# A change to a kernel

A Trainium2 kernel in raw Bass. Each change is traced through the code before it is run; then its result is given, and at the end why.

## The inputs

From the reference program:

~~~python
D_MODEL = 2048
BATCH = 1
SEQ = 256
DEPTH = 1
MEM_LEN = 256
EPS = 1e-6
GN_EPS = 1e-5
ROPE_THETA = 10000.0
HEAD_DIM = 64
ATT_Q_HEADS = 16
ATT_KV_HEADS = 2
ATT_WIDTH = ATT_Q_HEADS * HEAD_DIM
WINDOW = 128
BLOCK = 128
RET_HEADS = 4
RET_HEAD_DIM = 256
RET_WIDTH = RET_HEADS * RET_HEAD_DIM
RET_CHUNK = 128
MIX_WIDTH = ATT_WIDTH + RET_WIDTH
ATT_KV_WIDTH = ATT_KV_HEADS * HEAD_DIM
IN_COLS = ATT_WIDTH + 2 * ATT_KV_WIDTH + 4 * RET_WIDTH
XATT_HEADS = 4
XATT_HEAD_DIM = 128
XATT_WIDTH = XATT_HEADS * XATT_HEAD_DIM
PEER_HEADS = 8
PEER_N_KEYS = 128
PEER_N_EXPERTS = PEER_N_KEYS * PEER_N_KEYS
PEER_QUERY_DIM = 256
PEER_HALF_DIM = PEER_QUERY_DIM // 2
PEER_TOPK = 16
PEER_TOKEN_BLOCK = 128
kernel_name = "hymba_swa_retnet_peer_hybrid"
_drawn_inputs = setup_inputs
def setup_inputs(seed: int = 0) -> dict:
    key = jax.random.key(seed)
    ks = jax.random.split(key, 24)
    nrm = jax.random.normal
    f32 = jnp.float32
    def gain(k, n):
        return 1.0 + 0.02 * nrm(k, (DEPTH, n), f32)
    x = nrm(ks[0], (BATCH, SEQ, D_MODEL), f32)
    mem = nrm(ks[1], (BATCH, MEM_LEN, D_MODEL), f32)
    offsets = jax.random.randint(ks[2], (BATCH, 1), 0, 4096, dtype=jnp.int32)
    positions = offsets + jnp.arange(SEQ, dtype=jnp.int32)[None, :]
    return {
        "x": x,
        "mem": mem,
        "positions": positions,
        "mix_norm_gain": gain(ks[3], D_MODEL),
        "w_in": nrm(ks[4], (DEPTH, D_MODEL, IN_COLS), f32) * D_MODEL ** -0.5,
        "att_sinks": nrm(ks[5], (DEPTH, ATT_Q_HEADS), f32),
        "att_out_gain": gain(ks[6], ATT_WIDTH),
        "ret_out_gain": gain(ks[7], RET_WIDTH),
        "w_out": nrm(ks[8], (DEPTH, MIX_WIDTH, D_MODEL), f32) * MIX_WIDTH ** -0.5,
        "cross_norm_gain": gain(ks[9], D_MODEL),
        "mem_norm_gain": gain(ks[10], D_MODEL),
        "w_xq": nrm(ks[11], (DEPTH, D_MODEL, XATT_WIDTH), f32) * D_MODEL ** -0.5,
        "w_xk": nrm(ks[12], (DEPTH, D_MODEL, XATT_WIDTH), f32) * D_MODEL ** -0.5,
        "w_xv": nrm(ks[13], (DEPTH, D_MODEL, XATT_WIDTH), f32) * D_MODEL ** -0.5,
        "w_xo": nrm(ks[14], (DEPTH, XATT_WIDTH, D_MODEL), f32) * XATT_WIDTH ** -0.5,
        "ffn_norm_gain": gain(ks[15], D_MODEL),
        "w_peer_q": nrm(ks[16], (DEPTH, D_MODEL, PEER_HEADS * PEER_QUERY_DIM), f32) * D_MODEL ** -0.5,
        "peer_sub_keys": nrm(ks[17], (DEPTH, PEER_HEADS, 2, PEER_N_KEYS, PEER_HALF_DIM), f32) * PEER_HALF_DIM ** -0.5,
        "peer_u": nrm(ks[18], (DEPTH, PEER_N_EXPERTS, D_MODEL), f32) * D_MODEL ** -0.5,
        "peer_v": nrm(ks[19], (DEPTH, PEER_N_EXPERTS, D_MODEL), f32) * (PEER_HEADS * PEER_TOPK) ** -0.5,
        "final_norm_gain": 1.0 + 0.02 * nrm(ks[20], (D_MODEL,), f32),
    }
def setup_inputs(seed=0):
    import zlib
    import numpy as np
    out = dict(_drawn_inputs(seed))
    spreads = {}
    factors = {'att_sinks': 8.0,
     'att_out_gain': 4.74,
     'ret_out_gain': 8.0,
     'cross_norm_gain': 8.0,
     'mem_norm_gain': 8.0,
     'ffn_norm_gain': 52.975,
     'final_norm_gain': 8.286}
    for name, (base, spread) in spreads.items():
        noise = np.random.default_rng([zlib.crc32(name.encode()), seed]).standard_normal(out[name].shape)
        drawn = base * np.exp(spread * noise) if base else spread * noise
        out[name] = __import__('jax').numpy.asarray(drawn.astype(out[name].dtype))
    for name, factor in factors.items():
        out[name] = (out[name] * factor).astype(out[name].dtype)
    return out
~~~

## The kernel

This version passes the check below. Parts that the changes do not touch are left out, as marked.

~~~python
from contextlib import ExitStack
import concourse.bass as bass
from concourse import mybir
F32 = mybir.dt.float32
F32R = mybir.dt.float32r
BF16 = mybir.dt.bfloat16
I32 = mybir.dt.int32
U32 = mybir.dt.uint32
ALU = mybir.AluOpType
ACT = mybir.ActivationFunctionType
AX = mybir.AxisListType.X
P = 128
T = 256
TB = T // P
D = 2048
DC = D // P
# ... lines 17 to 21 left out
PH, NK, TOPK = 8, 128, 16
HP = 2 * PH
# ... lines 24 to 26 left out
PW = 1024
RAW = 4
SPL = 3
BODY = 12
IN_TILES = [(0, 512), (512, 512), (1024, 256)] + [(QR + 512 * n, 512) for n in range(8)]
W_IN = 0
W_XK = W_IN + DC * IN_COLS // PW
# ... lines 34 to 37 left out
W_PQ = W_XO + 8
FRONT = W_PQ + 32
U0 = FRONT
V0 = U0 + 2 * NK
END = V0 + 2 * NK
assert FRONT % BODY == 0
# ... lines 44 to 52 left out
CHUNKS_PER_BODY = BODY // 2
C_TABLES, C_GATE = 48, 54
C_ONES = C_GATE - 2
TD, TS, PARTS, PD = 224, 32, 4, 512
TOK_PAIRS = TD // 2
GROUPS = P // 4
# ... lines 59 to 68 stand in the diff
ANG_AT = 8192
Y_AT = TB * IN_COLS
# ... lines 71 to 91 left out
GAIN_AT = IOTA_AT - 6 * DC
# ... lines 93 to 101 left out
ZH_AT = Y_AT + 48
# ... lines 103 to 107 left out
QPT_AT = 19456
C_FREE = QPT_AT // TD
SK_AT = QPT_AT + HP * T
S_AT = SK_AT + HP * P
assert ZL_AT + DC * T <= QPT_AT and ZH_AT >= QXT_AT + XH * T and TMP_AT + DC * T <= ZH_AT
TK_AT = S_AT + TB * HP * P
# ... lines 114 to 130 left out
def hymba_layer(nc, x, mem, x_t, mem_t, pos, gain_cols, gain_rows, w_front, w_u, w_v, sub_keys, sinks,
                ident_d, iota_d, mask_d, decay_d, zeta_d, xi_d, inv_d, u_rows, sparse_d, x2_dram, out, out_rows):
    ctx = ExitStack()
    with ctx:
        def sb(name, shape, dt=F32):
            return ctx.enter_context(nc.sbuf_tensor(name, shape, dt))
        def sem(name):
            return ctx.enter_context(nc.semaphore(name))
        in_big = ExitStack()
        in_big.enter_context(nc.sbuf_tensor("below_z", [P, ZH_AT], F32))
        zh = in_big.enter_context(nc.sbuf_tensor("zh", [P, DC, T], F32R))
        zl = in_big.enter_context(nc.sbuf_tensor("zl", [P, DC, T], F32R))
        in_big.close()
        big = sb("big", [P, BIG])
        raw = sb("raw", [P, RAW, PW])
        whi = sb("whi", [P, SPL, PW], F32R)
        wlo = sb("wlo", [P, SPL, PW], F32R)
# ... lines 148 to 150 left out
        i2_table = of_u.enter_context(nc.sbuf_tensor("i2_table", [P, T], F32))
        hot2_rows = of_u.enter_context(nc.sbuf_tensor("hot2_rows", [P, 2, 2, 2, P], F32R))
        of_u.enter_context(nc.sbuf_tensor("hot_skew", [P, 16], F32))
        hot1_row = of_u.enter_context(nc.sbuf_tensor("hot1_row", [P, 2, P], F32R))
        of_u.close()
        gate_hi = sb("gate_hi", [P, 2, T], F32R)
# ... lines 157 to 164 stand in the diff
        ps = ctx.enter_context(nc.psum_tensor("ps", [P, 8, 512], F32))
        i1_table = ps[:, 3, 0:T]
        x2_inverse = ps[:, 2, 0:T]
        parts_table = ps[:, 6, :].rearrange("p (a b) -> p a b", a=2)
        def at(off, *dims):
            n = 1
            for d in dims:
                n *= d
            v = big[:, off:off + n]
            if len(dims) == 2:
                v = v.rearrange("p (a b) -> p a b", a=dims[0])
            if len(dims) == 3:
                v = v.rearrange("p (a b c) -> p a b c", a=dims[0], b=dims[1])
            if len(dims) == 4:
                v = v.rearrange("p (a b c d) -> p a b c d", a=dims[0], b=dims[1], c=dims[2])
            return v
# ... lines 181 to 208 left out
        XT = at(XT_AT, DC, T)
        MEMT = at(MEMT_AT, DC, T)
        GAIN = at(GAIN_AT, 6, DC)
# ... lines 212 to 216 left out
        TMP = at(TMP_AT, DC, T)
# ... lines 218 to 224 left out
        S = at(S_AT, TB * PH, 2 * NK)
        W = at(0, NK, TD)
# ... lines 227 to 229 left out
        PICK_GATE, PICK_R = at(PICK_AT + 2 * P, P), at(PICK_AT + 3 * P, 1)
        SUMS, WEIGHTS = at(PICK_AT, P), at(PICK_AT + P, P)
        IDX = [at(IDX_AT + k * P, P) for k in range(2)]
        X_S, X_GAINED, GAIN_S, LAST_GAIN_S = (at(TK_AT + k * PD, PD) for k in range(4))
        GATHERED = [gather_low[:, 0], gather_low[:, 1]] + [x2_back[:, k, :].rearrange("p (a b) -> p a b", a=4) for k in range(2)]
        v_rows = w_v.rearrange("k p (h w) -> (k p h) w", h=2)
        SQ, OUT = at(0, DC, TD), at(DC * TD, DC, TD)
        COPY = at(2 * DC * TD, 4, 2 * TD)
        LAST_VAR, LAST_ROOT, LAST_R, LAST_T = (at(10240 + k * TD, TD) for k in range(4))
        LAST_ONES = at(12288, P)
        raw_in = [sem(f"raw_in{i}") for i in range(RAW)]
        hi_done = sem("hi_done")
        lo_done = sem("lo_done")
        lo_v_done = sem("lo_v_done")
        used = sem("used")
# ... lines 245 to 250 left out
        row_in = [sem(f"row_in{i}") for i in range(4)]
        picks, rows_taken, residual_in = sem("picks"), sem("rows_taken"), sem("residual_in")
# ... lines 253 to 259 stand in the diff
        diag_ready, rb_ready, rb_out, rescaled = sem("diag_ready"), sem("rb_ready"), sem("rb_out"), sem("rescaled")
        xT_ready, xh_ready, xl_ready = sem("xT_ready"), sem("xh_ready"), sem("xl_ready")
# ... lines 262 to 276 left out
        gelu_done, act_taken = sem("gelu_done"), sem("act_taken")
        hot1, hot2, gate_mat, gated = sem("hot1"), sem("hot2"), sem("gate_mat"), sem("gated")
        joined_parts = sem("joined_parts")
# ... lines 280 to 290 left out
        block = ctx.enter_context(nc.Block())
        @block.sync
        def _(sp):
            def load(n0, j, source, split=lo_done):
                sp.wait_ge(split, n0 + (j - RAW + 1))
                sp.dma_start(raw[:, j % RAW, :], source).then_inc(raw_in[j % RAW], 16)
            for j in range(RAW):
                sp.dma_start(raw[:, j, :], w_front[j]).then_inc(raw_in[j], 16)
# ... lines 299 to 304 left out
            for j in range(RAW, BODY):
                load(0, j, w_front[j])
                if j - RAW < len(constants):
                    dst, src, arrived = constants[j - RAW]
                    sp.dma_start(dst, src).then_inc(arrived, 16)
# ... lines 310 to 333 stand in the diff
            for j in range(rest, 2 * NK):
                load(V0 - POOL_END, j, w_v[j], lo_v_done)
            sp.wait_ge(sparse_out, 1)
            sp.dma_start(out_rows, X_GAINED).then_inc(out_done, 16)
            for k in range(4):
                sp.wait_ge(y_out, k + 1)
                sp.dma_start(out[:, 4 * k:4 * k + 4, :], OUT[:, 4 * k:4 * k + 4, :]).then_inc(out_done, 16)
            sp.wait_ge(out_done, 80)
        @block.gpsimd
        def _(pool):
            def rest_of(n0, j):
# ... lines 345 to 358 stand in the diff
                    pool.wait_ge(residual_in, 1)
                if n >= 4:
# ... lines 361 to 366 left out
            pool.wait_ge(used, V0)
# ... lines 368 to 372 left out
        def _(act):
# ... lines 374 to 377 left out
            def load_rows(k):
                tb, cols = k // 2, slice(k % 2 * 1024, (k % 2 + 1) * 1024)
                act.dma_start(Y[:, tb, cols], x[0, tb * P:(tb + 1) * P, cols]).then_inc(x_in[tb], 16)
            def load_memory_rows(k):
                tb, cols = k // 2, slice(k % 2 * 1024, (k % 2 + 1) * 1024)
                act.dma_start(at(MEM_AT, TB, D)[:, tb, cols], mem[0, tb * P:(tb + 1) * P, cols]).then_inc(mem_in[tb], 16)
# ... lines 384 to 389 left out
            def root(n, var, to, cols):
                act.wait_ge(var_ready, n)
                nc.scalar.activation(stats[:, to:to + cols], stats[:, var:var + cols], ACT.Sqrt).then_inc(root_ready, 1)
            def high(j, n0=0):
                act.wait_ge(raw_in[j % RAW], (n0 + (j // RAW * RAW + RAW)) * (16 // RAW))
                if not (isinstance(n0, int) and n0 + j < SPL):
                    act.wait_ge(used, n0 + (j - SPL + 1))
                nc.scalar.activation(whi[:, j % SPL, :], raw[:, j % RAW, :], ACT.Copy).then_inc(hi_done, 1)
            def split_high(v, b):
# ... lines 399 to 401 left out
                elif v != A_X2:
                    act.wait_ge(used, freed_by[v] + b + 1)
# ... lines 404 to 411 left out
            def normed_high(q):
                act.wait_ge(used, freed_by[A_NORMED] + 1)
                act.wait_ge(rescaled, q + 1)
                m = slice(q * DC // NORM_STEPS, (q + 1) * DC // NORM_STEPS)
                nc.scalar.activation(xh[:, m, :], TMP[:, m, :], ACT.Copy).then_inc(xh_ready, 1)
            def split_heads(h):
                act.wait_ge(x_oT, h + 1)
                nc.scalar.activation(xh[:, DC - XH + h, :], ps[:, HEAD_BANK[h], 0:T], ACT.Copy).then_inc(xh_ready, 1)
# ... lines 420 to 450 left out
            def gates(k):
                t = 9 + k
                act.wait_ge(used, TILE_END[t])
# ... lines 454 to 474 left out
            def store_x2(tb):
                act.wait_ge(tile_out, N_XO)
                act.dma_start(x2_dram[tb * P:(tb + 1) * P, :], X1[:, tb, :]).then_inc(x2_out, 16)
            do = {"x": lambda b: split_high(A_X, b), "mem": lambda b: split_high(A_MEM, b),
# ... lines 479 to 489 left out
                  "load_memory": load_memory, "gates": gates, "load_x": load_x,
                  "load_keys": load_keys, "cross_exps": cross_exps, "store_x2": store_x2}
            for j in range(U0):
                high(j)
# ... lines 494 to 501 stand in the diff
                high(j, U0)
                for what, k in ACT_POINTS.get(U0 + j, ()):
# ... lines 504 to 533 stand in the diff
                nc.scalar.activation(whi[:, (V0 + j) % SPL, :], raw[:, j % RAW, :], ACT.Copy).then_inc(hi_done, 1)
            def gated_high(k0, k):
# ... lines 536 to 548 stand in the diff
                if j == 4:
                    act.wait_ge(act_taken, NK)
# ... lines 551 to 553 left out
                for p in range(PARTS):
                    part, cols = slice(p * TS, (p + 1) * TS), slice(p * PD, (p + 1) * PD)
                    if j == 3:
                        act.dma_start(X_S[part, :], x2_dram[TD:T, cols]).then_inc(x_s_in, 16)
                    if j == 6:
                        act.dma_start(GAIN_S[part, :], gain_rows[0, cols].partition_broadcast(TS)).then_inc(gain_s_in, 16)
                    if j == 9:
                        act.dma_start(LAST_GAIN_S[part, :], gain_rows[1, cols].partition_broadcast(TS)).then_inc(last_gain_s_in, 16)
                if j % 2 == 0:
                    gated_high(0, j // 2)
            with act.Fori(1, FOLD_BODY) as i:
                for j in range(BODY):
                    high_v(i * BODY, j)
                    if j % 2 == 0:
                        gated_high(i * CHUNKS_PER_BODY, j // 2)
            for j in range(BODY):
                high_v(FOLD_BODY * BODY, j)
                if j % 2 == 0:
                    gated_high(FOLD_BODY * CHUNKS_PER_BODY, j // 2)
                if j == 2:
                    act.wait_ge(folded, 1)
                    nc.scalar.activation(WEIGHTS.rearrange("p (a b) -> p a b", a=2), ps[:, 0:2, 2 * TD:512], ACT.Gelu,
# ... lines 576 to 601 left out
        def _(dve):
            n = [0]
            def step(ins):
                n[0] += 1
                ins.then_inc(dve_step, 1)
                dve.wait_ge(dve_step, n[0])
# ... lines 608 to 704 left out
            def in_tile(t):
                c0, w = IN_TILES[t]
                dve.wait_ge(used, TILE_END[t])
# ... lines 708 to 830 left out
            def memory_keys(_):
                dve.wait_ge(used, W_XK + 8)
# ... lines 833 to 841 left out
            def out_tile(first, t, pieces, banks, other):
                dve.wait_ge(used, first + pieces * (t + 1))
                cols = slice(512 * t, 512 * t + 512)
                nc.vector.tensor_tensor(X1[:, :, cols], ps[:, banks:banks + 2, :], other[:, :, cols], ALU.add).then_inc(tile_out, 1)
# ... lines 846 to 858 left out
            dve.wait_ge(used, W_XQ + 8)
# ... lines 860 to 884 left out
            for h in range(XH):
                dve.wait_ge(xh_ready, A_O + h + 1)
                m = DC - XH + h
                nc.vector.tensor_tensor(xl[:, m, :], ps[:, HEAD_BANK[h], 0:T], xh[:, m, :], ALU.subtract).then_inc(xl_ready, 1)
# ... lines 889 to 901 left out
            def query_tile(t):
                dve.wait_ge(used, W_PQ + 8 * t + 8)
# ... lines 904 to 906 left out
            def quarter(q):
                return slice(q * DC // NORM_STEPS, (q + 1) * DC // NORM_STEPS)
            def joined(q):
                step(nc.vector.tensor_tensor(TMP[:, quarter(q), :], zh[:, quarter(q), :], zl[:, quarter(q), :], ALU.add))
            def normed(q):
                m = quarter(q)
                nc.vector.tensor_tensor(TMP[:, m, :], TMP[:, m, :], x2_inverse.unsqueeze(1).broadcast_to([P, DC // NORM_STEPS, T]),
                                        ALU.mult).then_inc(rescaled, 1)
            def normed_low(q):
                dve.wait_ge(xh_ready, A_NORMED + q + 1)
                m = quarter(q)
                nc.vector.tensor_tensor(xl[:, m, :], TMP[:, m, :], xh[:, m, :], ALU.subtract).then_inc(xl_ready, 1)
# ... lines 919 to 928 left out
            normed_low(2)
# ... lines 930 to 942 stand in the diff
                v = at(o, *dims)
# ... lines 944 to 953 left out
            where = small(ROWS, TOPK).bitcast(U32)
# ... lines 955 to 965 stand in the diff
                for half in (slice(0, 8), slice(8, 16)):
# ... lines 967 to 971 left out
                    if half.start == 0:
                        step(ins)
# ... lines 974 to 981 stand in the diff
                                                  v[:, r, 1, :].unsqueeze(1).broadcast_to([P, TOPK, TOPK]), ALU.add)
                step(ins)
                for half in (slice(0, 8), slice(8, 16)):
                    for r in pair:
                        ins = nc.vector.max(GE[:, r, half], cand[:, r - r0, :])
                    step(ins)
                    for r in pair:
                        ins = nc.vector.max_index(where[:, r, half], GE[:, r, half], cand[:, r - r0, :])
                    step(ins)
                    if half.start == 0:
# ... lines 992 to 999 stand in the diff
            ixf = at(QPT_AT, ROWS, 2, TOPK)
# ... lines 1001 to 1009 left out
            for p in range(2):
                for h in range(2):
                    some = slice(h * slots, (h + 1) * slots)
                    step(nc.vector.tensor_tensor(oh, iota[:, 0:TOPK].unsqueeze(1).broadcast_to([P, slots, TOPK]),
                                                 abf[:, p, some].unsqueeze(2).broadcast_to([P, slots, TOPK]), ALU.is_equal))
                    oh4 = oh.rearrange("p (r s) k -> p r s k", s=TOPK)
# ... lines 1016 to 1028 stand in the diff
            high = hot2_rows[:, 0].rearrange("p a b c -> p (a b c)")[:, 0:T]
            step(nc.vector.tensor_copy(rest, ps[:, 5, 0:T]))
            step(nc.vector.tensor_copy(high, rest))
            nc.vector.tensor_copy(parts_table[:, 0, :], high)
            step(nc.vector.tensor_tensor(parts_table[:, 1, :], rest, high, ALU.subtract))
# ... lines 1034 to 1038 left out
                ins = nc.vector.tensor_scalar(IDX[k], IDX[k], float(rows), None, ALU.mult)
            step(ins)
# ... lines 1041 to 1048 stand in the diff
                    parts = parts_table[:, :, t].broadcast_to([P, 2, P])
                    ins = nc.vector.scalar_tensor_tensor(hot2_rows[:, q, m], iota[:, :].unsqueeze(1).broadcast_to([P, 2, P]),
                                                         i2_table[:, t], parts, ALU.is_equal, ALU.mult)
                ins.then_inc(hot2, 1)
            def hot_i1(g):
                nc.vector.tensor_tensor(hot1_row[:, :, :], iota[:, :].unsqueeze(1).broadcast_to([P, 2, P]),
                                        i1_table[:, bass.ds(g * 2, 2)].unsqueeze(2).broadcast_to([P, 2, P]),
                                        ALU.is_equal).then_inc(hot1, 1)
            def take_chunk(k0, c, pairs):
                dve.wait_ge(gelu_done, k0 + (c + 1 - C_ONES))
# ... lines 1059 to 1094 stand in the diff
                    s = (V0 + j) % SPL
                    nc.vector.tensor_tensor(wlo[:, s, :], raw[:, j % RAW, :], whi[:, s, :], ALU.subtract).then_inc(lo_v_done, 1)
                if j % 2 == 0:
                    dve.wait_ge(ghi_done, j // 2 + 1)
                    nc.vector.tensor_tensor(gate_lo[:, j // 2 % 2, 0:TD], W[:, j // 2, :],
                                            gate_hi[:, j // 2 % 2, 0:TD], ALU.subtract).then_inc(glo_done, 1)
# ... lines 1101 to 1109 left out
            def v_row(slot):
# ... lines 1111 to 1114 left out
                    return
                if slot > 1:
# ... lines 1117 to 1126 stand in the diff
            done = [0, 0]
            for j in range(4, 2 * NK):
                if j == 2 * NK - 1:
                    dve.wait_ge(norm_folded, 1)
                    nc.vector.tensor_scalar(stats[:, VAR + N_LAST:VAR + N_LAST + 1], ps[:, 2, 2 * TD:2 * TD + 1], 1.0 / D, EPS,
                                            ALU.mult, ALU.add).then_inc(var_ready, 1)
                v_step(j, split=V0 + j >= POOL_END)
# ... lines 1134 to 1137 left out
                while done[0] < P and j >= (10 if done[0] < 8 else 20) + done[0] * 3 // 4:
# ... lines 1139 to 1143 left out
                while done[1] < P and j >= FOLD_BODY * BODY + 7 + done[1] * 7 // 8:
                    v_row(done[1])
                    done[1] += 1
                if j == LAST_ROWS:
                    assert done[1] == P
# ... lines 1149 to 1164 left out
            nc.vector.tensor_copy(COPY[:, 0, :], ps[:, 0, 0:2 * TD]).then_inc(bank_copied, 1)
# ... lines 1166 to 1170 left out
            nc.vector.tensor_scalar(LAST_VAR, ps[:, 0, 0:TD], 1.0 / D, EPS, ALU.mult, ALU.add).then_inc(var_ready, 1)
# ... lines 1172 to 1178 left out
            for k in range(4):
# ... lines 1180 to 1182 left out
                ins.then_inc(y_out, 1)
        @block.tensor
        def _(pe):
# ... lines 1186 to 1194 left out
            def three(out_ap, sh, sl, mh, ml, start, stop):
                nc.tensor.matmul(out_ap, sh, mh, start=start, stop=False)
                nc.tensor.matmul(out_ap, sh, ml, start=False, stop=False)
                return nc.tensor.matmul(out_ap, sl, mh, start=False, stop=stop)
            def rows_piece(n, c0, width, last_chunk, banks, at_chunk=0, half_done=None):
                pe.wait_ge(lo_done, n + 1)
                s = n % SPL
                for tb in range(TB):
                    for c in range(PW // width):
                        m = c0 + c
                        t = slice(tb * P, (tb + 1) * P)
                        cols = slice(c * width, (c + 1) * width)
# ... lines 1207 to 1210 left out
                ins.then_inc(used, 1)
            def cols_piece(n, c0, last_chunk, banks, hi=xh, lo=xl):
                pe.wait_ge(lo_done, n + 1)
                s = n % SPL
                for c in range(2):
                    for b in range(4):
                        m = c0 + c
                        cols = slice(c * 512 + b * P, c * 512 + (b + 1) * P)
                        ins = three(ps[:, banks[b], 0:T], whi[:, s, cols], wlo[:, s, cols], hi[:, m, :], lo[:, m, :],
                                    m == 0, m == last_chunk)
                ins.then_inc(used, 1)
# ... lines 1222 to 1407 left out
            for t in range(4):
# ... lines 1409 to 1412 left out
                for j in range(8):
                    if t == 0:
                        pe.wait_ge(xl_ready, A_X2 + j + 1)
                    cols_piece(W_PQ + 8 * t + j, 2 * j, DC - 1, (2, 3, 6, 7) if t % 2 else (0, 1, 4, 5), zh, zl)
# ... lines 1417 to 1427 left out
                                           QPT[:, hp, tb * P:(tb + 1) * P], SK[:, hp, :], start=True, stop=True)
                ins.then_inc(key_scores, 1)
# ... lines 1430 to 1451 stand in the diff
                ins.then_inc(gate_mat, 1)
            pe.wait_ge(tile_out, N_PQ - 1)
            pe.wait_ge(keys_in, 16)
            for j in range(BODY):
                if j < 2:
                    pe.wait_ge(xl_ready, A_NORMED + NORM_STEPS // 2 * (j + 1))
                u_piece(0, j)
# ... lines 1459 to 1465 left out
            with pe.Fori(1, C_TABLES // CHUNKS_PER_BODY) as i:
                for j in range(BODY):
                    u_piece(i, j)
            pe.wait_ge(gates_ready, 1)
            CH = at(TK_AT + 256, 2, T)
            GE = at(TK_AT, T)
# ... lines 1472 to 1476 left out
            last = slice(P, 2 * P)
            for k, src in enumerate((CH[:, 0, last], CH[:, 1, last], GE[:, last], stats[:, R + N_X2 + 1:R + N_X2 + 2])):
                w = P if k < 3 else 1
                ins = nc.tensor.matmul(ps[:, 7, k * P:k * P + w], SEL, src, start=True, stop=True)
            ins.then_inc(table_T, 1)
            with pe.Fori(C_TABLES // CHUNKS_PER_BODY, C_GATE // CHUNKS_PER_BODY) as i:
# ... lines 1483 to 1504 stand in the diff
                for c in chunks:
                    m = half * 8 + c
                    cols = slice(c * P, (c + 1) * P)
                    out = ps[:, m // 2, m % 2 * TD:(m % 2 + 1) * TD]
                    opens = first and m % 2 == 0
                    nc.tensor.matmul(out, whi[:, s, cols], gate_hi[:, g, 0:TD], start=opens, stop=False, skip_group_check=True)
                    nc.tensor.matmul(out, whi[:, s, cols], gate_lo[:, g, 0:TD], start=False, stop=False, skip_group_check=True)
                    ins = nc.tensor.matmul(out, wlo[:, s, cols], gate_hi[:, g, 0:TD], start=False, stop=last, skip_group_check=True)
                return ins
            def v_piece(n0, k0, j, first=False):
# ... lines 1515 to 1521 stand in the diff
                if first and j == 0:
                    v_products(s, g, half, range(4, 8), True)
                    pe.wait_ge(act_taken, NK)
                    ins = v_products(s, g, half, range(4), True)
                else:
                    ins = v_products(s, g, half, range(8), first)
                ins.then_inc(used, 1)
            pe.wait_ge(gated, TOK_PAIRS)
            pe.wait_ge(act_taken, NK - 2)
            for j in range(BODY):
                v_piece(0, 0, j, first=j < 2)
            with pe.Fori(1, 2) as i:
                for j in range(BODY):
                    v_piece(i * BODY, i * CHUNKS_PER_BODY, j)
            pe.wait_ge(x2_in, 32)
            for m in range(DC):
                for tb, w in ((0, P), (1, TD - P)):
                    c0 = m % 2 * TD + tb * P
                    ins = nc.tensor.matmul(ps[:, m // 2, c0:c0 + w], x2_back[:, tb, m * P:(m + 1) * P], ident[:, 0:w],
                                           start=False, stop=False, skip_group_check=True)
            ins.then_inc(residual_in, 1)
            with pe.Fori(2, FOLD_BODY) as i:
                for j in range(BODY):
                    v_piece(i * BODY, i * CHUNKS_PER_BODY, j)
# ... lines 1546 to 1560 left out
            nc.tensor.matmul(ps[:, 2, 2 * TD:2 * TD + 1], FOLD, stats[:, SPARSE_R:SPARSE_R + 1],
                             start=False, stop=False, skip_group_check=True).then_inc(norm_folded, 1)
# ... lines 1563 to 1565 left out
            for half in range(2):
                pe.wait_ge(lo_v_done, END - POOL_END - 1 + half)
                v_products((END - 2 + half) % SPL, (NK - 1) % 2, half, range(8), last=True).then_inc(rows_done, 1)
# ... lines 1569 to 1721 left out
~~~

## The check

Each version is built for the chip and then run in the instruction-level simulator with its race detector on. The run must end, and the outputs must be finite and agree with the reference within bounds. A version can fail by a data race, a semaphore race, a deadlock, NaN or inf, wrong values, a read of memory that it has not written, or a refusal by the build. The simulator fills memory that was never written with NaN and refuses most reads of bytes that still belong to an earlier tile. The race detector takes semaphore waits and drains, with what follows from them, as order. Queue order serves between TensorE's matmuls and transposes, except in the row-tile case below; on another engine it does not order a compute instruction's write after an earlier compute instruction's read, whatever the distance. It also counts as data races, when nothing orders them, two engines on one PSUM bank and 32-partition quadrant, reads included; two matmuls from different row tiles of one tiling mode into one bank and quadrant; and two Pool instructions in which different Q7 cores both read or both write the same 16 partitions, the cores being counted from each operand's start partition. A wait on an engine's compute instruction covers its earlier compute instructions. Most reads of SBUF or PSUM bytes last written under another tensor's name are refused, padding included.

## Change 1, to the kernel above

~~~diff
--- before.py
+++ after.py
@@ -59,10 +59,8 @@
 ACT_BANKS = 3
 POOL_END = V0 + 8
 FOLD_BODY, LAST_ROWS = 10, 242
-U_LOW_AFTER = {0: 1, 10: 4}
-U_LOW_EARLY = {4: 2, 8: 3, 14: 5}
+PAIRS_PER_BODY = 10
 assert POOL_END == V0 + BODY - RAW and POOL_END % BODY == 0 and CHUNKS_PER_BODY % ACT_BANKS == 0
-LO_V = FRONT + 2 * NK // BODY * (BODY - 1) + 2 * NK % BODY
 BIG = NK * T
 H_AT = 0
 XT_AT = 4096
@@ -157,8 +155,8 @@
         gate_lo = sb("gate_lo", [P, 2, T], F32R)
         sb("rest_of_gates", [P, 576])
         first = ExitStack()
-        xh = first.enter_context(nc.sbuf_tensor("xh", [P, DC, T], F32R))
-        xl = first.enter_context(nc.sbuf_tensor("xl", [P, DC, T], F32R))
+        x_parts = first.enter_context(nc.sbuf_tensor("x_parts", [P, 2, DC, T], F32R))
+        xh, xl = x_parts[:, 0], x_parts[:, 1]
         first.close()
         x2_back = sb("x2_back", [P, TB, D])
         gather_low = sb("gather_low", [P, 2, 4, PD])
@@ -253,7 +251,7 @@
         folded, sparse_gelu, norm_folded, sparse_out = sem("folded"), sem("sparse_gelu"), sem("norm_folded"), sem("sparse_out")
         ones_ready, bank_copied, sq_act, sq_dve, last_sums = (sem("ones_ready"), sem("bank_copied"), sem("sq_act"), sem("sq_dve"),
                                                               sem("last_sums"))
-        lo_u_done, y_out = sem("lo_u_done"), sem("y_out")
+        sums_joined, y_out = sem("sums_joined"), sem("y_out")
         angle_in, sink_in = sem("angle_in"), sem("sink_in")
         x2_out, x2_in, out_done = sem("x2_out"), sem("x2_in"), sem("out_done")
         squares, var_ready, root_ready = sem("squares"), sem("var_ready"), sem("root_ready")
@@ -310,24 +308,14 @@
             with sp.Fori(1, FRONT // BODY) as i:
                 for j in range(BODY):
                     load(i * BODY, j, w_front[i * BODY + j])
-            for j in range(BODY):
-                load(U0, j, w_u[j])
-            def load_u(i, j, source):
-                if j == 3:
-                    sp.wait_ge(lo_u_done, i)
-                elif j < 3:
-                    sp.wait_ge(lo_done, i * (BODY - 1) + (FRONT - BODY + 1 + j + BODY - RAW + 1))
-                else:
-                    sp.wait_ge(lo_done, i * (BODY - 1) + (FRONT + j - RAW + 1))
-                sp.dma_start(raw[:, j % RAW, :], source).then_inc(raw_in[j % RAW], 16)
-            with sp.Fori(1, 2 * NK // BODY) as i:
+            with sp.Fori(0, 2 * NK // BODY) as i:
                 for j in range(BODY):
-                    load_u(i, j, w_u[i * BODY + j])
+                    load(i * BODY + U0, j, w_u[i * BODY + j])
             rest = 2 * NK // BODY * BODY
             for j in range(rest, 2 * NK):
-                load_u(2 * NK // BODY, j - rest, w_u[j])
+                load(U0, j, w_u[j])
             for j in range(BODY):
-                load(LO_V, j, w_v[j])
+                load(V0, j, w_v[j])
             with sp.Fori(1, 2 * NK // BODY) as i:
                 for j in range(BODY):
                     load(i * BODY + (V0 - POOL_END), j, w_v[i * BODY + j], lo_v_done)
@@ -345,14 +333,9 @@
                 pool.wait_ge(hi_done, n0 + (j + 1))
                 nc.gpsimd.tensor_tensor(wlo[:, j % SPL, :], raw[:, j % RAW, :], whi[:, j % SPL, :],
                                         ALU.subtract).then_inc(lo_done, 1)
-            with pool.Fori(0, FRONT // BODY) as i:
+            with pool.Fori(0, POOL_END // BODY) as i:
                 for j in range(BODY):
                     rest_of(i * BODY, j)
-            with pool.Fori(FRONT // BODY, V0 // BODY) as i:
-                for j in range(BODY - 1):
-                    rest_of(i * BODY, j)
-            for j in range(BODY):
-                rest_of(V0 // BODY * BODY, j)
             def gather_group(k, g, table):
                 n = k * GROUPS + g
                 if n in (2, 3):
@@ -494,8 +477,10 @@
                 for what, k in ACT_POINTS.get(j, ()):
                     do[what](k)
             def gelu(k0, c):
-                nc.scalar.activation(W[:, k0 + c, :], ps[:, c % ACT_BANKS, 0:TD], ACT.Gelu).then_inc(act_taken, 1)
-            def gelu_in_place(c):
+                act.wait_ge(sums_joined, k0 + (c + 1))
+                nc.scalar.activation(W[:, k0 + c, :], W[:, k0 + c, :], ACT.Gelu).then_inc(act_taken, 1)
+            def gelu_in_place(k0, c):
+                act.wait_ge(sums_joined, k0 + (c + 1))
                 a = ps[:, c % ACT_BANKS, 0:TD]
                 nc.scalar.activation(a, a, ACT.Gelu).then_inc(gelu_done, 1)
             for j in range(BODY):
@@ -504,30 +489,30 @@
                     do[what](k)
                 if j == 4:
                     act.wait_ge(x2_out, 32)
-                if j % 2 == 0 and j >= 4:
+                if j % 2 == 1 and j >= 5:
                     gelu(0, j // 2 - 2)
             def body(i):
                 for j in range(BODY):
                     high(j, i * BODY + U0)
-                    if j % 2 == 0:
+                    if j % 2 == 1:
                         gelu(i * CHUNKS_PER_BODY - ACT_BANKS, j // 2 - 2 + ACT_BANKS)
-            with act.Fori(1, C_TABLES // CHUNKS_PER_BODY) as i:
+            with act.Fori(1, C_TABLES // CHUNKS_PER_BODY - 1) as i:
                 body(i)
             act.wait_ge(top_ready, 1)
             act.dma_start(at(SPARSE_AT, 258), sparse_d).then_inc(sparse_in, 16)
             GE = at(TK_AT, TB * PH, TOPK)
             nc.scalar.activation(GE, GE, ACT.Exp).then_inc(top_exp, 1)
-            with act.Fori(C_TABLES // CHUNKS_PER_BODY, C_GATE // CHUNKS_PER_BODY) as i:
+            with act.Fori(C_TABLES // CHUNKS_PER_BODY - 1, C_GATE // CHUNKS_PER_BODY) as i:
                 body(i)
             with act.Fori(C_GATE // CHUNKS_PER_BODY, NK // CHUNKS_PER_BODY) as i:
                 for j in range(BODY):
                     high(j, i * BODY + U0)
-                    if j % 2 == 0:
-                        gelu_in_place(j // 2 - 2 + ACT_BANKS)
+                    if j % 2 == 1:
+                        gelu_in_place(i * CHUNKS_PER_BODY - ACT_BANKS, j // 2 - 2 + ACT_BANKS)
             for j in range(NK // CHUNKS_PER_BODY * BODY, 2 * NK):
                 high(j, U0)
-                if j % 2 == 0:
-                    gelu_in_place(j // 2 - 2)
+                if j % 2 == 1:
+                    gelu_in_place(0, j // 2 - 2)
             def high_v(n0, j):
                 act.wait_ge(raw_in[j % RAW], (n0 + (j // RAW * RAW + RAW + V0 // RAW * RAW)) * (16 // RAW))
                 act.wait_ge(used, n0 + (V0 + j - SPL + 1))
@@ -536,13 +521,13 @@
                 nc.scalar.activation(gate_hi[:, k % 2, 0:TD], W[:, k0 + k, :], ACT.Copy).then_inc(ghi_done, 1)
             assert V0 % RAW == 0
             high_v(0, 0)
-            gelu_in_place(NK - 2)
+            gelu_in_place(0, NK - 2)
             act.wait_ge(gated, TOK_PAIRS)
             gated_high(0, 0)
             gated_high(0, 1)
             high_v(0, 1)
             act.wait_ge(used, V0)
-            gelu_in_place(NK - 1)
+            gelu_in_place(0, NK - 1)
             high_v(0, 2)
             for j in range(3, BODY):
                 high_v(0, j)
@@ -930,13 +915,27 @@
             query_tile(2)
             normed_low(3)
             query_tile(3)
+            def join(k0, c):
+                dve.wait_ge(used, k0 * 2 + (U0 + 2 * (c + 1)))
+                sums = ps[:, c % ACT_BANKS, 0:2 * TD].rearrange("p (h t) -> p t h", h=2)
+                late = not isinstance(k0, int) or k0 + c >= C_ONES
+                nc.vector.reduce_sum(ps[:, c % ACT_BANKS, 0:TD] if late else W[:, k0 + c, :], sums, AX).then_inc(sums_joined, 1)
+            chunk = iter(range(NK))
+            dve.wait_ge(x2_out, 32)
             for tb in range(TB):
+                join(0, next(chunk))
+                if tb:
+                    join(0, next(chunk))
                 dve.wait_ge(key_scores, tb + 1)
                 nc.vector.tensor_scalar(S[:, tb * PH:(tb + 1) * PH, :],
                                         ps[:, 4:8, :].rearrange("p a (b c) -> p (a b) c", b=2),
                                         stats[:, R + N_X2 + tb:R + N_X2 + tb + 1], None, ALU.mult).then_inc(key_scores_out, 1)
             dve.wait_ge(key_scores_out, 2)
-            nc.vector.memset(W[:, C_ONES:C_FREE, :], 1.0)
+            some = (C_ONES + C_FREE) // 2
+            nc.vector.memset(W[:, C_ONES:some, :], 1.0)
+            join(0, next(chunk))
+            nc.vector.memset(W[:, some:C_FREE, :], 1.0)
+            join(0, next(chunk))
             o = TK_AT
             def small(*dims):
                 nonlocal o
@@ -955,11 +954,6 @@
             cand = small(2, TOPK * TOPK)
             assert o <= IOTA_AT
             LOW = -3.0e38
-            def u_low(i):
-                dve.wait_ge(hi_done, i * BODY + (U0 + BODY))
-                nc.vector.tensor_tensor(wlo[:, (BODY - 1) % SPL, :], raw[:, (BODY - 1) % RAW, :], whi[:, (BODY - 1) % SPL, :],
-                                        ALU.subtract).then_inc(lo_u_done, 1)
-            u_low(0)
             for r0 in range(0, ROWS, 2):
                 pair = (r0, r0 + 1)
                 lists = [(r, p, S[:, r, p * NK:(p + 1) * NK]) for r in pair for p in range(2)]
@@ -974,8 +968,7 @@
                         for r, p, keys in lists:
                             ins = nc.vector.match_replace(keys, v[:, r, p, half], keys, LOW)
                         step(ins)
-                        if r0 in U_LOW_EARLY:
-                            u_low(U_LOW_EARLY[r0])
+                    join(0, next(chunk))
                 for r in pair:
                     ins = nc.vector.tensor_tensor(cand[:, r - r0, :].rearrange("p (a b) -> p a b", a=TOPK),
                                                   v[:, r, 0, :].unsqueeze(2).broadcast_to([P, TOPK, TOPK]),
@@ -992,8 +985,7 @@
                         for r in pair:
                             ins = nc.vector.match_replace(cand[:, r - r0, :], GE[:, r, half], cand[:, r - r0, :], LOW)
                         step(ins)
-                if r0 in U_LOW_AFTER:
-                    u_low(U_LOW_AFTER[r0])
+                    join(0, next(chunk))
             top1 = stats[:, TOP:TOP + 16]
             step(nc.vector.tensor_copy(top1.unsqueeze(2), GE[:, :, 0:1]))
             nc.vector.tensor_tensor(GE, GE, top1.unsqueeze(2).broadcast_to([P, 16, TOPK]), ALU.subtract).then_inc(top_ready, 1)
@@ -1016,13 +1008,17 @@
                     keys = ixf[:, h * PH:(h + 1) * PH, p, :].unsqueeze(2).broadcast_to([P, PH, TOPK, TOPK])
                     step(nc.vector.tensor_tensor(oh4, oh4, keys, ALU.mult))
                     step(nc.vector.reduce_sum(CH[:, p, some], oh, AX))
-                    if p == 0 and h == 0:
-                        u_low(6)
+                    join(0, next(chunk))
+                    if h == 1:
+                        join(0, next(chunk))
             dve.wait_ge(top_exp, 1)
             step(nc.vector.reduce_sum(top1, GE, AX))
             step(nc.vector.reciprocal(top1, top1))
             nc.vector.tensor_tensor(GE, GE, top1.unsqueeze(2).broadcast_to([P, 16, TOPK]), ALU.mult).then_inc(gates_ready, 1)
-            u_low(7)
+            k = next(chunk)
+            while k < C_TABLES:
+                join(0, k)
+                k = next(chunk)
             dve.wait_ge(table_T, 1)
             nc.vector.tensor_copy(i2_table[:, :], ps[:, 3, T:2 * T])
             rest = at(TK_AT + T, T)
@@ -1041,8 +1037,14 @@
             for k in range(2):
                 ins = nc.vector.tensor_scalar(IDX[k].bitcast(I32), IDX[k], ROW_OF[:, k:k + 1], None, ALU.add)
             ins.then_inc(picks, 1)
-            step(nc.vector.memset(W[:, C_FREE:NK, :], 1.0))
-            u_low(8)
+            join(0, k)
+            some = (C_FREE + NK) // 2
+            nc.vector.memset(W[:, C_FREE:some, :], 1.0)
+            join(0, next(chunk))
+            step(nc.vector.memset(W[:, some:NK, :], 1.0))
+            for k in range(C_TABLES + 2, C_ONES):
+                join(0, next(chunk))
+            assert next(chunk) == C_ONES
             def hot_i2(g, q):
                 for m in range(2):
                     t = bass.ds(g * 2 + m, 1)
@@ -1059,36 +1061,42 @@
                 if not (isinstance(pairs, int) and pairs == 0):
                     dve.wait_ge(gated, pairs)
                 nc.vector.tensor_tensor(W[:, k0 + c, :], ps[:, c % ACT_BANKS, 0:TD], W[:, k0 + c, :], ALU.mult).then_inc(act_taken, 1)
-            def gate_step(i, j, last=TOK_PAIRS):
-                g = i * BODY + j
+            def gate_step(i, j, last=None):
+                q = j - j // 6
+                g = i * PAIRS_PER_BODY + q
+                if j % 2:
+                    join(i * CHUNKS_PER_BODY + C_GATE, j // 2)
+                if j % 6 == 5:
+                    return
                 dve.wait_ge(gate_mat, g + 1)
-                if last > j + 1:
+                if last is None or g + 1 < last:
                     hot_i1(g + 1)
-                gates = ps[:, 7, j % 2 * T:(j % 2 + 1) * T].rearrange("p (m k) -> p m k", m=2)
-                nc.vector.reduce_sum(gates, ps[:, 4 + j % 2, :].rearrange("p (m h k) -> p m k h", m=2, h=2), AX).then_inc(joined_parts, 1)
+                gates = ps[:, 7, q % 2 * T:(q % 2 + 1) * T].rearrange("p (m k) -> p m k", m=2)
+                nc.vector.reduce_sum(gates, ps[:, 4 + q % 2, :].rearrange("p (m h k) -> p m k h", m=2, h=2), AX).then_inc(joined_parts, 1)
                 if j % 2 == 0:
                     take_chunk(i * CHUNKS_PER_BODY + (C_GATE - CHUNKS_PER_BODY), j // 2 - 2 + CHUNKS_PER_BODY, g)
                 dve.wait_ge(act_taken, i * CHUNKS_PER_BODY + (C_ONES + 1 + j // 2))
                 dve.wait_ge(joined_parts, g + 1)
                 w = W[:, :, bass.ds(g * 2, 2)]
                 nc.vector.tensor_tensor(w, gates.rearrange("p m k -> p k m"), w, ALU.mult).then_inc(gated, 1)
-                if last > j + 2:
-                    hot_i2(g + 2, j % 2)
+                if last is None or g + 2 < last:
+                    hot_i2(g + 2, q % 2)
             hot_i1(0)
             hot_i2(0, 0)
             hot_i2(1, 1)
-            full = TOK_PAIRS // BODY
+            for k in range(C_ONES, C_GATE):
+                join(0, k)
+            full = TOK_PAIRS // PAIRS_PER_BODY
             for j in range(BODY):
                 gate_step(0, j)
-                if j == 8:
-                    u_low(C_GATE // CHUNKS_PER_BODY)
             with dve.Fori(1, full) as i:
                 for j in range(BODY):
                     gate_step(i, j)
-                    if j == 8:
-                        u_low(i + C_GATE // CHUNKS_PER_BODY)
-            for j in range(TOK_PAIRS - full * BODY):
-                gate_step(full, j, TOK_PAIRS - full * BODY)
+            left = TOK_PAIRS - full * PAIRS_PER_BODY
+            for j in range(left):
+                gate_step(full, j, TOK_PAIRS)
+            joins_done = C_GATE + full * CHUNKS_PER_BODY + left // 2
+            takes_done = joins_done - 2
             def v_step(j, split=True):
                 if split:
                     dve.wait_ge(hi_done, V0 + j + 1)
@@ -1117,10 +1125,10 @@
                     dve.wait_ge(rows_taken, P + slot - 1)
                 acc = X_GAINED if slot % 2 else X_S
                 nc.vector.scalar_tensor_tensor(acc, row, weight, acc, ALU.mult, ALU.add).then_inc(rows_taken, 1)
-            for k in range(C_ONES + TOK_PAIRS // 2, NK - 1):
-                if k % CHUNKS_PER_BODY == 4:
-                    u_low(k // CHUNKS_PER_BODY)
+            for k in range(takes_done, NK - 1):
                 take_chunk(0, k, TOK_PAIRS)
+                if k + 2 < NK:
+                    join(0, k + 2)
             v_step(0, split=False)
             v_step(2, split=False)
             take_chunk(0, NK - 1, TOK_PAIRS)
@@ -1430,22 +1438,22 @@
             def u_piece(i, j):
                 if j % 2 == 0 and not (isinstance(i, int) and i == 0 and j < 2 * ACT_BANKS):
                     pe.wait_ge(act_taken, i * CHUNKS_PER_BODY + (j // 2 - ACT_BANKS + 1))
-                if j == BODY - 1:
-                    pe.wait_ge(lo_u_done, i + 1)
-                else:
-                    pe.wait_ge(lo_done, i * (BODY - 1) + (FRONT + j + 1))
+                pe.wait_ge(lo_done, i * BODY + (U0 + j + 1))
                 s = j % SPL
                 for c in range(8):
                     m = j % 2 * 8 + c
                     cols = slice(c * P, (c + 1) * P)
-                    ins = three(ps[:, j // 2 % ACT_BANKS, 0:TD], whi[:, s, cols], wlo[:, s, cols], xh[:, m, 0:TD], xl[:, m, 0:TD],
-                                m == 0, m == DC - 1)
+                    sums = ps[:, j // 2 % ACT_BANKS, :]
+                    nc.tensor.matmul(sums[:, 0:2 * TD], whi[:, s, cols], x_parts[:, :, m, 0:TD], start=m == 0, stop=False,
+                                     skip_group_check=True)
+                    ins = nc.tensor.matmul(sums[:, TD:2 * TD], wlo[:, s, cols], xh[:, m, 0:TD], start=False, stop=m == DC - 1,
+                                           skip_group_check=True)
                 ins.then_inc(used, 1)
             def gate_products(i, j):
-                pe.wait_ge(hot1, i * BODY + (j + 1))
-                pe.wait_ge(hot2, i * BODY + (j + 1))
+                pe.wait_ge(hot1, i * PAIRS_PER_BODY + (j + 1))
+                pe.wait_ge(hot2, i * PAIRS_PER_BODY + (j + 1))
                 if not (isinstance(i, int) and i == 0 and j < 2):
-                    pe.wait_ge(gated, i * BODY + (j - 1))
+                    pe.wait_ge(gated, i * PAIRS_PER_BODY + (j - 1))
                 for m in range(2):
                     ins = nc.tensor.matmul(ps[:, 4 + j % 2, m * 2 * P:(m + 1) * 2 * P], hot1_row[:, m, :],
                                            hot2_rows[:, j % 2, m].rearrange("p a b -> p (a b)"), start=True, stop=True)
@@ -1483,22 +1491,22 @@
                 for j in range(BODY):
                     u_piece(i, j)
             first = C_GATE // CHUNKS_PER_BODY
-            full = TOK_PAIRS // BODY
+            full = TOK_PAIRS // PAIRS_PER_BODY
+            left = TOK_PAIRS - full * PAIRS_PER_BODY
             for j in range(BODY):
                 u_piece(first, j)
-                gate_products(0, j)
+                if j % 6 < 5:
+                    gate_products(0, j - j // 6)
             with pe.Fori(1, full) as i:
                 for j in range(BODY):
                     u_piece(i + first, j)
-                    gate_products(i, j)
-            left = TOK_PAIRS - full * BODY
+                    if j % 6 < 5:
+                        gate_products(i, j - j // 6)
             for j in range(BODY):
                 u_piece(first + full, j)
                 if j < left:
                     gate_products(full, j)
-            with pe.Fori(first + full + 1, 2 * NK // BODY) as i:
-                for j in range(BODY):
-                    u_piece(i, j)
+            assert first + full + 1 == 2 * NK // BODY
             for j in range(2 * NK - 2 * NK // BODY * BODY):
                 u_piece(2 * NK // BODY, j)
             def v_products(s, g, half, chunks, first=False, last=False):
@@ -1515,7 +1523,7 @@
                 if j % 2 == 0:
                     pe.wait_ge(glo_done, k0 + (j // 2 + 1))
                 if isinstance(n0, int) and n0 + V0 + j < POOL_END:
-                    pe.wait_ge(lo_done, LO_V + j + 1)
+                    pe.wait_ge(lo_done, V0 + j + 1)
                 else:
                     pe.wait_ge(lo_v_done, n0 + (V0 - POOL_END + j + 1))
                 s, g, half = (V0 + j) % SPL, j // 2 % 2, j % 2
~~~

### Trace

1. Hunks in order.
 - Constants: `PAIRS_PER_BODY = 10`; the `U_LOW_*` names and `LO_V` go.
 - `x_parts` [P,2,DC,T] replaces `xh` and `xl`, same bytes.
 - Semaphore `lo_u_done` becomes `sums_joined`.
 - SP loads U with plain `load`. Pool splits every piece up to `POOL_END`.
 - ACT: `gelu` works in place on W, `gelu_in_place` in PSUM; both wait `sums_joined`. Gelus move to odd j, and the Exp comes one body earlier.
 - DVE: `join` sums two halves of banks 0..2. It replaces `u_low` and is interleaved through top-k, tables, memsets and gate steps.
 - PE: one 448-column matmul plus one 224-column matmul per chunk. Gate pairs go ten per body.

2. Are split counts right? FRONT and POOL_END divide by 12, so `lo_done` equals global piece + 1. `load(V0, j)` waits at most V0+8 = POOL_END, and `v_piece` waits V0+j+1 for j<8. `wlo` reuse: `rest_of` waits `hi_done`, and ACT's `high` already waited `used` for piece p-3. That chain closes it.

3. Is the matmul sound? `sums[:, 0:448]` fits one 512-word bank. The first matmul at m=0 has start and sets the bits of all 448 columns; the second adds wlo·xh onto 224:448. The sum of the halves holds all three products. The moving operand is [P,2,224] against a 448-wide output, and the Trainium skill does not say whether a builder minds. 448 columns is within the moving limit of 512.

4. Is `join` legal? It has one PSUM input and an fp32 output. PE refills bank c only after `act_taken` for chunk k-3, which follows `sums_joined`. W[0] overlaps older `big` data: `dve.wait_ge(x2_out, 32)` covers the store, and `used` ≥ U0+2 follows PE's wait on both halves of `xl_ready`.

5. Key scores: DVE does join 0, then waits `key_scores` 1; then joins 1 and 2, then waits 2. The PE call sites are left out, so a cycle there cannot be decided.

6. Join counts. tb loop: 0,1,2. Around the memsets: 3,4. Eight pairs with two joins in each of two half loops: 32, chunks 5..36. One-hot loop: 3 per p, 37..42. `k = next(chunk)` then gives 43, the while loop joins 43..47, and it leaves k = 48. ACT's Exp follows gelu 39, which needs join 39; DVE reaches 42 before `top_exp`, so nothing locks.

7. Gate phase: q = j - j//6 gives 0..4, then 5..9; j=5 and 11 only join. full=11, left=2. Takes run 52..118, joins to 120, so takes_done = 119. The tail loop takes 119..126 and joins 121..127. Middle trip i=1, j=2: g=12, take 59, whose join came in the trip before at j=11. PE parity j-j//6 matches hot2 and bank 4+q%2. Body count 9+11+1 = 21 = 256//12. Counters agree.

8. Which chunk does `join(0, k)` after `picks` take? The intended value is 48, left over from the while loop. But directly above it, in the same function scope, stands
 `for k in range(2): ins = nc.vector.tensor_scalar(IDX[k].bitcast(I32), ...)`.
 That leaves k = 1, and the call is `join(0, 1)`. The later `next(chunk)` gives 49, and `range(C_TABLES + 2, C_ONES)` joins 50 and 51, so the assert on C_ONES still holds and the build does not notice. Chunk 48 is never joined.

9. What does `join(0, 1)` do? It waits `used` ≥ U0+4, long met. It reads `ps[:, 1, 0:448]`, writes W[:,1] (not late) and raises `sums_joined` to 49. Bank 1 belongs at this point to chunk 46 and then chunk 49 (49%3 = 1).

10. Is that read ordered with PE? The last orderings DVE took from PE are join 47 (`used` ≥ U0+96) and `table_T`. After `table_T`, PE runs body 8: chunk 48, then chunk 49, which waits only `act_taken` ≥ 47, i.e. gelu 46. Gelu 46 needs `sums_joined` ≥ 47, already given by join 46. Split waits come from Pool and ACT. ACT's highs of pieces 98 and 99 come before and around gelu 47, which needs `sums_joined` ≥ 48, given by join 47. So neither does chunk 49 wait for `join(0, 1)`, nor does `join(0, 1)` wait for chunk 49. TensorE writes and VectorE reads bank 1, all quadrants, with nothing between. By the Trainium skill's PSUM page such a pair on one bank and quadrant is a collision.

11. Further damage: ACT's gelu 48 waits `sums_joined` ≥ 49, met by the false join, and reads W[:,48], columns 10752..10975. From 10800 on those bytes were last written under `zh` (ZH_AT = 10752+48), so that read is refused too. W[:,1] loses its gelu result as well. Which is met first? Gelu 48 sits at j = 9-4 = 5 of body 8, after `high` of piece 101, which needs `used` ≥ U0+99: piece 98, the first of chunk 49, is already written into bank 1. Gelu 48 also needs the false join finished. Both racing accesses therefore precede the refused read on every schedule.

12. Ranking: the unordered bank 1 access between `join(0, 1)` and chunk 49 is certain and comes before the stale read of W[:,48]; wrong values would come last. The shape question and the unseen key-score sites remain lesser risks. The forecast is a data race.

Verdict before the run: it fails with a data race (chance of passing: 4 in 100).

### Result

The version failed with a data race.

~~~text
PsumBankConflict: PSUM bank conflict (core 0): DVE READ(ps) and the earlier PE WRITE(ps) both use PSUM bank 1, partitions 0-31, and nothing orders them: the earlier instruction is PE instruction #4753 and engine DVE is only synchronized with PE instructions through #4712.
Prior Instruction I-10399 :  PE Matmult out=[dt.float32@ps_set+512:[[4096, 128], [1, 448]]] in=[dt.float32r@x_parts_set+1024:[[8192, 128], [4096, 2], [1, 224]], dt.float32r@whi_set+2560:[[3072, 128], [1, 128]]] start_tensor_calc=False stop_tensor_calc=False tile_size=(128, 128) tile_position=(0, 0) 
Current Instruction I-4307 : DVE TensorReduce wait:S[used]>=184 out=[dt.float32@big_set+224:[[32768, 128], [1, 224]]] in=[dt.float32@ps_set+512:[[4096, 128], [1, 224], [224, 2]]] op=AluOpType.add axis=AxisListType.X  update:S[sums_joined]++1
~~~

## Trying a fix

Steps 8 to 10 found it: `used>=184` is U0 + 4, and the TensorReduce output at `big_set+224` is W[:,1], so the DVE read is `join(0, 1)`, unordered with the PE write to bank 1. Naming `C_TABLES` restores chunk 48; `next(chunk)` would skip it.

~~~diff
--- before.py
+++ after.py
@@ -1038,5 +1038,5 @@
                 ins = nc.vector.tensor_scalar(IDX[k].bitcast(I32), IDX[k], ROW_OF[:, k:k + 1], None, ALU.add)
             ins.then_inc(picks, 1)
-            join(0, k)
+            join(0, C_TABLES)
             some = (C_FREE + NK) // 2
             nc.vector.memset(W[:, C_FREE:some, :], 1.0)
~~~

The patched join waits for U0 + 98 pieces, so both halves of chunk 48 are in bank 0, and chunk 51 refills that bank only after gelu 48. Joins 49 to 51 follow in turn, and the later counts meet at 127. W[:,48] is then written under `big` before ACT reads it. The gate phase has not yet run in this form, so a fault hidden there, or numerical error, remains the main risk. Chance of passing: 85 in 100.

The patched version stopped with an error in the simulator.

~~~text
RuntimeError: an output partially overlaps an input of the same instruction, and the engine reads and writes as it goes rather than reading the whole input first, so it would read bytes it has already written. Use disjoint tensors, an exact alias, or a layout whose writes trail its reads.
~~~

### A second try, on top of the first

The first fault is gone and one that it hid shows. The message names no instruction. Among the printed lines only the late `join` fits: from chunk 52 on, it writes `ps[:, c % ACT_BANKS, 0:TD]`, while `sums` reads columns 0 to 447 of that same bank as interleaved halves, which is an overlap but no exact alias. Earlier joins write W and passed. The change set it off with the `late` branch. The sums need other bytes: W holds gates by then, so two slots at `TK_AT` serve, inside the later `X_S`, with GE and CH read out before `table_T`. A slot's reuse must follow ACT's read: before join k, DVE has taken chunk k - 2, hence waited for its gelu. ACT's `k0` must be even for its slot parity to agree.

~~~diff
--- before.py
+++ after.py
@@ -483,5 +483,5 @@
                 act.wait_ge(sums_joined, k0 + (c + 1))
                 a = ps[:, c % ACT_BANKS, 0:TD]
-                nc.scalar.activation(a, a, ACT.Gelu).then_inc(gelu_done, 1)
+                nc.scalar.activation(a, at(TK_AT + c % 2 * T, TD), ACT.Gelu).then_inc(gelu_done, 1)
             for j in range(BODY):
                 high(j, U0)
@@ -509,5 +509,5 @@
                     high(j, i * BODY + U0)
                     if j % 2 == 1:
-                        gelu_in_place(i * CHUNKS_PER_BODY - ACT_BANKS, j // 2 - 2 + ACT_BANKS)
+                        gelu_in_place(i * CHUNKS_PER_BODY - 2 * ACT_BANKS, j // 2 - 2 + 2 * ACT_BANKS)
             for j in range(NK // CHUNKS_PER_BODY * BODY, 2 * NK):
                 high(j, U0)
@@ -920,5 +920,5 @@
                 sums = ps[:, c % ACT_BANKS, 0:2 * TD].rearrange("p (h t) -> p t h", h=2)
                 late = not isinstance(k0, int) or k0 + c >= C_ONES
-                nc.vector.reduce_sum(ps[:, c % ACT_BANKS, 0:TD] if late else W[:, k0 + c, :], sums, AX).then_inc(sums_joined, 1)
+                nc.vector.reduce_sum(at(TK_AT + c % 2 * T, TD) if late else W[:, k0 + c, :], sums, AX).then_inc(sums_joined, 1)
             chunk = iter(range(NK))
             dve.wait_ge(x2_out, 32)
~~~

Join and gelu no longer overlap their inputs, and the slots of chunks k and k + 1 differ. The `X_S` load waits for `used` of V0 + 1, which follows `act_taken` of NK and so the last gelu's read. The shifted arguments leave chunk and bank unchanged. The main risk is a left-out line that still needs the first 480 words at `TK_AT`; the printed uses of GE, CH and `rest` all end earlier. A later hidden fault is also possible. Chance of passing: 82 in 100.

The patched version passed the check.

The message named no instruction; the pass, with the late sums moved out of their own bank, bears out the late `join` as the one refused. The patched version was not run on a chip. Both faults are cured with no added wait. Given up is the in-place gelu: ACT reads two slots of `big`. "before join k, DVE has taken chunk k - 2" is false for joins 52 and 53: takes begin at 52, and these fill each slot first.

## Why change 1 failed

The first rule is the check's own: two engines on one PSUM bank and 32-partition quadrant need an order. Before the change no chunk number crossed the `IDX` loop; the calls of `u_low` there had literal arguments.

The second rule is the simulator's, as its message puts it for this instruction: an output may be disjoint from an input, be its exact alias, or trail its reads in layout; here a partial overlap that it did not take for trailing was refused. Before the change PSUM accumulated all three products in one run of 224 columns, so `gelu_in_place` read and wrote an exact alias. Splitting the sums into two halves made the late reduction's output half of its input. Taken element by element, the late join writes column t only after it reads columns t and 224 + t, so the printed patterns show no byte read after it was written; the simulator refused the layout all the same, and for this second fault harm on a chip is not shown.

On a chip, the first fault harms too. Overlapping accesses raise `PSUM_COLLISION` by the Trainium skill's PSUM page; and whatever the timing, by the code, W[:,1] is overwritten and W[:,48] never receives its sums (not run).

The trace in hindsight. The forecast was right, and step 8 decided it by following `k` through the `IDX` loop; step 10 showed that nothing orders the pair. Step 4 fell short: it checked the PSUM input count and the output's type, but not that a late join's output overlaps its input. Step 12 therefore left that out of its risks, and the first fault hid it.

The runs settle step 3's doubt, since the 448-column matmul was built and ran. The patched version settles step 5's: the key-score sites lock nothing. Step 10's "last orderings" rested partly on left-out lines. Step 11's refused read through `zh` rests on unprinted writers and was not run; the patched version joins chunk 48 before its gelu, so it lacks that fault.

To carry over. When a change carries a chunk number in a Python variable across older code of the same function, check every loop and assignment between the two for the same name. Recount which chunk each call then joins, since a closing assert on the iterator does not see it. Where an instruction writes into the region that it reads, compare the two access patterns: for instructions like this kernel's gelu and late `join`, an exact alias is accepted, and a partial overlap, as the message puts it, needs a layout whose writes trail its reads.
